# A change to a kernel

A Trainium2 kernel in raw Bass. Each change is traced through the code before it is run; then its result is given, and at the end why.

## The inputs

From the reference program:

~~~python
D_MODEL = 1024
BATCH = 1
SEQ = 512
DEPTH = 1
HEAD_DIM = 64
NSA_HEADS = 8
NSA_KV_GROUPS = 2
FOX_HEADS = 8
ROT_DIM = HEAD_DIM // 4
ROPE_THETA = 500000.0
CMP_BLOCK = 32
CMP_STRIDE = 16
SEL_BLOCK = 64
N_SEL = 8
WINDOW = 512
Q_BLOCK = 128
N_EXPERTS = 32
TOP_K = 4
D_FF = D_MODEL
SWIGLU_ALPHA = 1.702
SWIGLU_LIMIT = 7.0
MOE_BLOCK = 128
NORM_EPS = 1e-6
NEG = -1e30
FORCE_BONUS = 1e4
NSA_Q = NSA_HEADS * HEAD_DIM
NSA_KV = NSA_KV_GROUPS * HEAD_DIM
NSA_GATE = NSA_HEADS * 3
FOX_W = FOX_HEADS * HEAD_DIM
IN_SIZES = [NSA_Q, NSA_KV, NSA_KV, NSA_KV, NSA_KV, NSA_KV, NSA_KV, NSA_GATE, FOX_W, FOX_W, FOX_W, FOX_HEADS, D_MODEL, D_MODEL]
IN_COLS = sum(IN_SIZES)
IN_SPLITS = [int(v) for v in np.cumsum(IN_SIZES)[:-1]]
kernel_name = 'hybrid_nsa_fox_moe_block'
_drawn_inputs = setup_inputs
def setup_inputs(seed: int = 0) -> dict:
    key = jax.random.key(seed)
    ks = jax.random.split(key, 20)
    L, D, E, F = DEPTH, D_MODEL, N_EXPERTS, D_FF
    nrm = lambda k, shape: jax.random.normal(k, shape, jnp.float32)
    return {
        'x': nrm(ks[0], (BATCH, SEQ, D)),
        'positions': jax.random.randint(ks[1], (BATCH, 1), 0, 1024, jnp.int32) + jnp.arange(SEQ, dtype=jnp.int32)[None, :],
        'norm1_g': 1.0 + 0.02 * nrm(ks[2], (L, D)),
        'w_in': nrm(ks[3], (L, D, IN_COLS)) * D ** -0.5,
        'cmp_pos_emb': 0.1 * nrm(ks[4], (L, 2, CMP_BLOCK, HEAD_DIM)),
        'cmp_w1': nrm(ks[5], (L, 2, CMP_BLOCK * HEAD_DIM, HEAD_DIM)) * (CMP_BLOCK * HEAD_DIM) ** -0.5,
        'cmp_w2': nrm(ks[6], (L, 2, HEAD_DIM, HEAD_DIM)) * HEAD_DIM ** -0.5,
        'fox_f_bias': 2.0 + 0.5 * nrm(ks[7], (L, FOX_HEADS)),
        'w_proj_nsa': nrm(ks[8], (L, NSA_Q, D)) * NSA_Q ** -0.5,
        'w_proj_fox': nrm(ks[9], (L, FOX_W, D)) * FOX_W ** -0.5,
        'w_out': nrm(ks[10], (L, D, D)) * D ** -0.5,
        'norm2_g': 1.0 + 0.02 * nrm(ks[11], (L, D)),
        'router_w': nrm(ks[12], (L, D, E)) * D ** -0.5,
        'router_b': 0.01 * nrm(ks[13], (L, E)),
        'expert_w1': nrm(ks[14], (L, E, D, 2 * F)) * D ** -0.5,
        'expert_b1': 0.01 * nrm(ks[15], (L, E, 2 * F)),
        'expert_w2': nrm(ks[16], (L, E, F, D)) * F ** -0.5,
        'expert_b2': 0.01 * nrm(ks[17], (L, E, D)),
        'norm_f_g': 1.0 + 0.02 * nrm(ks[18], (D,)),
    }
def setup_inputs(seed=0):
    import zlib
    import numpy as np
    out = dict(_drawn_inputs(seed))
    spreads = {}
    factors = {'expert_b1': 8.0, 'expert_b2': 8.0, 'norm_f_g': 2.908}
    for name, (base, spread) in spreads.items():
        noise = np.random.default_rng([zlib.crc32(name.encode()), seed]).standard_normal(out[name].shape)
        drawn = base * np.exp(spread * noise) if base else spread * noise
        out[name] = __import__('jax').numpy.asarray(drawn.astype(out[name].dtype))
    for name, factor in factors.items():
        out[name] = (out[name] * factor).astype(out[name].dtype)
    return out
~~~

## The kernel

This version passes the check below. Parts that the changes do not touch are left out, as marked.

~~~python
from contextlib import ExitStack
import numpy as np
import concourse.bass as bass
from concourse import mybir
F32 = mybir.dt.float32
BF16 = mybir.dt.bfloat16
F16 = mybir.dt.float16
I32 = mybir.dt.int32
ALU = mybir.AluOpType
ACT = mybir.ActivationFunctionType
AX = mybir.AxisListType
P = 128
S = 512
D = 1024
NT = S // P
NK = D // P
DH = 64
NH = 8
G = 2
HPG = NH // G
CB, CS = 32, 16
NC = (S - CB) // CS + 1
ROT = DH // 4
E = 32
TOPK = 4
F = D
TG = 32
NG = 3
CAP = NG * TG
SLOTS = 576
MAX_EXTRA = (TOPK * S - 1) // (CAP + 1)
NX = 24
EPS = 1e-6
UNPLACED = 1024.0
HOT_PARTS = ((0, 4), (4, 16), (16, E))
NEG = -1e30
SCALE = DH ** -0.5
ALPHA, LIMIT = 1.702, 7.0
# ... lines 39 to 44 left out
P_LEN = 1280
PT_OFF = {0: 0, 1: 4, 3: 7, 2: 8}
# ... lines 47 to 54 left out
        self.eng, self.sem, self.n, self.turn = eng, sem, 0, 0
    def link(self, ins):
        ins.then_inc(self.sem, 1)
        self.n += 1
        self.eng.wait_ge(self.sem, self.turn + self.n)
# ... lines 60 to 73 left out
O_BANK, WORK = 6, 7
class Fills:
    def __init__(self, start, names, i=0):
        self.at = {n: start + k for k, n in enumerate(names)}
# ... lines 78 to 91 left out
def hybrid_block(nc, x, positions, norm1_g, w_in, cmp_pos_emb, cmp_w1, cmp_w2, fox_f_bias, w_proj_nsa,
                 w_proj_fox, w_out, norm2_g, router_w, router_b, expert_w1, expert_b1, expert_w2,
                 expert_b2, norm_f_g, rope_freqs, out):
    with ExitStack() as ctx:
        def sb(name, shape, dt=F32):
            return ctx.enter_context(nc.sbuf_tensor(name, shape, dt))
        def sem(name):
            return ctx.enter_context(nc.semaphore(name))
# ... lines 100 to 140 left out
        v_fox = sb("v_fox", [P, NT, P])
        pT = sb("pT", [P, 2, P_LEN])
# ... lines 143 to 146 left out
        mask = sb("mask", [P, S])
# ... lines 148 to 151 left out
        ident = sb("ident", [P, P])
# ... lines 153 to 162 left out
        lf = sb("lf", [P, 3, NT, NH])
        ones8, decay = oT_fox[0:NH, 0, :], oT_fox[0:NH, 1:3, :]
        pos_i = oT_fox[0:DH, 3, :].bitcast(I32)
        hid = pcT[:, :, :].rearrange("p a s -> p (a s)")[:, 0:3 * 2 * G * NC].rearrange(
# ... lines 167 to 170 left out
        ps = ctx.enter_context(nc.psum_tensor("ps", [P, 8, 512], F32))
        o_bank = ps[:, O_BANK, :]
        def work(b):
            return ps[:, b, :]
        def scores(h, t):
            bank, at = {3: (0, 0), 2: (1, 0), 0: (1, 384), 1: (2, 0)}[t]
# ... lines 177 to 190 left out
        dve_step = sem("dve_step")
# ... lines 192 to 200 left out
        sines = sem("sines")
# ... lines 202 to 213 stand in the diff
        scores_ready = sem("scores_ready")
# ... lines 215 to 220 left out
        pT_ready = sem("pT_ready")
        pT_free = sem("pT_free")
# ... lines 223 to 232 left out
        table_d = nc.dram_tensor("table", (S + 2, D), F32, kind="Internal").ap()
        y_d = nc.dram_tensor("y", (TOPK * S, D), F32, kind="Internal").ap()
        NOWHERE = TOPK * S
# ... lines 236 to 243 left out
        bias = pT_f[0:3 * E, 1024:1024 + 3 * D // 2].bitcast(BF16)
        b_cols = (slice(0, 2 * F), slice(2 * F, 3 * F))
        pick = pT_f[0:3 * E, 0:E * TG // 2].bitcast(BF16).rearrange("p (e m) -> p e m", e=E)
        pick_up, pick_down = (pT_f[0:3 * E, 512 + TG * n:512 + TG * (n + 1)].bitcast(BF16)
# ... lines 248 to 263 left out
        earlier, ones = (v_win[:, n, :].bitcast(F16)[:, 0:P] for n in range(2))
# ... lines 265 to 273 left out
        idx_x, idx_half, idx_quarter = (idx[:, E * n:E * n + E] for n in range(3))
# ... lines 275 to 278 left out
        row_of, row_pad = v_fox[0:CAP, 0, 0:E], v_fox[:, 0, E:3 * E]
# ... lines 280 to 287 left out
        xg = halves(oTn_f)
# ... lines 289 to 291 left out
        gt_b, up_b, sg_b, act_b = (v[:, 0:NG * 256].rearrange("p (g n) -> p g n", g=NG) for v in halves(mix_f))
# ... lines 293 to 295 left out
        hc_g, hc_u = ps[:, 0:NG, 0:256], ps[:, 0:NG, 256:512]
        y_ps = ps[:, 4:6, :].rearrange("p a b -> p (a b)")[:, 0:768]
        y_half = y_d.rearrange("a (h d) -> (a h) d", h=2)
        y_quarter = y_d.rearrange("a (h d) -> (a h) d", h=4)
        def turned_x2(u, c, end):
            return ps[:, 5 if u == 2 * NT - 1 and c >= 2 else u, c * P:end * P]
# ... lines 302 to 308 stand in the diff
        w_o_loaded = sem("w_o_loaded")
# ... lines 310 to 327 left out
        table_full = sem("table_full")
# ... lines 329 to 338 left out
        w1_used = sem("w1_used")
        w2_used = sem("w2_used")
        now_ready = sem("now_ready")
        xg_loaded = [sem("xg_loaded%d" % b) for b in range(2)]
        xT_full = sem("xT_full")
        xT_ready = sem("xT_ready")
        gt_ready = sem("gt_ready")
        hc_free = sem("hc_free")
# ... lines 347 to 357 left out
        ov_pe = sem("ov_pe")
# ... lines 359 to 365 left out
        ov_part = sem("ov_part")
        ov_done = sem("ov_done")
        glu_ready = sem("glu_ready")
        now_y_ready = sem("now_y_ready")
# ... lines 370 to 375 stand in the diff
            for t in range(NT):
# ... lines 377 to 389 left out
            def load_q(i):
                for a in range(G):
                    sp.dma_start(w_q[:, :, a * DH:(a + 1) * DH],
                                 w_in_v[:, :, bass.ds(C_Q + a * HPG * DH + i * DH, DH)]).then_inc(w_q_loaded, 16)
            def load_gate(c, b):
                for n, at in enumerate((C_GN, C_GF)):
                    sp.dma_start(w_gate[b][n], w_in_v[:, :, bass.ds(at + P * c, P)]).then_inc(w_gate_loaded[b], 16)
# ... lines 397 to 413 left out
            def load_fox(j, part):
                at = (C_FQ, C_FK, C_FV)[part]
# ... lines 416 to 462 left out
            def load_mix(c, b):
# ... lines 464 to 468 left out
                sp.dma_start(w["pf"][:, :, :], src[:, :, bass.ds(P * c, P)]).then_inc(s, 16)
# ... lines 470 to 479 left out
            for row in (0, S + 1):
                sp.dma_start(table_d[row:row + 1, :], zero_sb).then_inc(table_stored, 16)
# ... lines 482 to 494 left out
            def store_table(t):
                sp.wait_ge(x_normed, NT + t + 1)
                sp.dma_start(table_d[1 + t * P:1 + (t + 1) * P, :], xn2[:, t, :]).then_inc(table_stored, 16)
# ... lines 498 to 505 left out
            sp.wait_ge(out_full, 2 * NT)
# ... lines 507 to 512 stand in the diff
                for c in range(NK):
                    sp.wait_ge(w1_used, NK * (e - 1) + c + 1)
# ... lines 515 to 528 left out
            with sp.Fori(0, MAX_EXTRA) as o:
                with sp.If(total > o):
# ... lines 531 to 533 left out
                    sp.sem_inc(sp_took, 1)
                    sp.dma_start(over_f[0:CAP, 0:1], slots_d[bass.ds(first, CAP), :]).then_inc(ov_idx, 16)
                    for q in range(4):
                        part = slice(TG * q, TG * q + TG)
                        sp.dma_start(over_f[part, 1:2], slots_d[bass.ds(first + TG * (q // 2), TG), :]).then_inc(ov_idx, 16)
                        sp.dma_start(over_f[part, 2:3], slots_d[bass.ds(first + 2 * TG, TG), :]).then_inc(ov_idx, 16)
# ... lines 540 to 556 left out
        def _(pool):
            step = Steps(pool, pool_step)
            def take(semaphore, value):
                pool.wait_ge(semaphore, value)
                pool.sem_inc(pool_took, 1)
# ... lines 562 to 569 left out
            half = ROT // 2
# ... lines 571 to 631 left out
            for j in range(3):
                part = pick[E * j:E * (j + 1), :, :]
                pool.wait_ge(consts2, 6 + j)
                pool.affine_select(out=part, in_=part, compare_op=ALU.is_equal, fill=0.0, base=0,
                                   pattern=[[-1, E], [0, TG]], channel_multiplier=1).then_inc(consts2, 1)
# ... lines 637 to 642 stand in the diff
            def gathered(b):
                pool.indirect_dma_start(out=xg[b][0:CAP, :], out_offset=None, in_=table_d,
                                        in_offset=bass.IndirectOffsetOnAxis(ap=now_x[b][0:CAP, :], axis=0))\
                    .then_inc(xg_loaded[b], 16)
            def now_scatter(e, b):
                for cols, now in ((idx_half, now_half), (idx_quarter, now_quarter)):
                    col = cols[:, e:e + 1] if isinstance(e, int) else cols[:, bass.ds(e, 1)]
                    pool.tensor_copy(now[b], col).then_inc(now_y_ready, 1)
            def scattered(b):
                pool.indirect_dma_start(out=y_half, out_offset=bass.IndirectOffsetOnAxis(ap=now_half[b], axis=0),
                                        in_=yb[b][:, 0:512], in_offset=None, bounds_check=2 * NOWHERE - 1, oob_is_err=False)\
                    .then_inc(y_stored[b], 16)
                pool.indirect_dma_start(out=y_quarter, out_offset=bass.IndirectOffsetOnAxis(ap=now_quarter[b], axis=0),
                                        in_=yb[b][:, 512:768], in_offset=None, bounds_check=4 * NOWHERE - 1, oob_is_err=False)\
                    .then_inc(y_stored[b], 16)
# ... lines 658 to 667 stand in the diff
            for k in range(TOPK):
                pool.wait_ge(dest_ready, k + 1)
                for t in range(NT):
                    pool.indirect_dma_start(out=slots_d, out_offset=bass.IndirectOffsetOnAxis(
                        ap=dest_i[:, k, t:t + 1], axis=0), in_=slot_val[:, t, k:k + 1], in_offset=None)\
                        .then_inc(slots_stored, 16)
            pool.wait_ge(idx_ready, 4)
            def block(e, b, more, scatter):
                o = 1 - b
# ... lines 677 to 683 stand in the diff
                    take(y_ready, e)
                    picked(pick_down, e + 1, o, pick_down_ready)
                    now_scatter(e - 1, o)
                    take(now_y_ready, 2 * e)
# ... lines 688 to 706 left out
            pool.sem_inc(ov_over, 1)
            with pool.Fori(0, MAX_EXTRA) as o:
                with pool.If(total > o):
# ... lines 710 to 713 left out
                    pool.indirect_dma_start(out=xg[0][0:CAP, :], out_offset=None, in_=table_d,
                                            in_offset=bass.IndirectOffsetOnAxis(ap=now_x[0][0:CAP, :], axis=0))\
# ... lines 716 to 727 left out
        def _(act):
# ... lines 729 to 746 left out
            for c in range(0, NK, 2):
                b, n = pre("hT%d" % c)
                act.wait_ge(work_full[b], n + 1)
                act.activation(hT[:, c, :], work(b), ACT.Copy, scale=g1[:, c:c + 1]).then_inc(work_free[b], 1)
            for k, name in enumerate(("kc", "vc")):
                b, n = pre(name)
                act.wait_ge(work_full[b], n + 1)
                for g in range(G):
                    src = work(b)[g * DH:(g + 1) * DH, :]
                    act.activation(kv_c[0:DH, k, g, :], src, ACT.Copy).then_inc(act_step, 1)
                    last = act.activation(kv_c[DH:P, k, g, 0:S - 1], src[:, 1:S], ACT.Copy)
                last.then_inc(work_free[b], 1)
            for name, dst in (("ks", q_plain), ("kw", q_rope)):
                b, n = pre(name)
                act.wait_ge(work_full[b], n + 1)
                act.activation(dst[:, 0, :], work(b)[0:DH, :], ACT.Copy).then_inc(act_step, 1)
                act.activation(dst[:, 1, :], work(b)[DH:P, :], ACT.Copy).then_inc(work_free[b], 1)
                act.wait_ge(work_free[b], n + 1)
                act.sem_inc(raw_k_ready, 1)
# ... lines 766 to 769 left out
            for k in range(2):
# ... lines 771 to 773 left out
                act.activation(lf[:, 0, tt, :], src[:, :, N_VW - NH:], ACT.Copy).then_inc(act_step, 1)
                act.activation(v_win[:, tt, :], src[:, :, 0:P], ACT.Copy).then_inc(act_step, 1)
                act.activation(gates[:, :, tt].rearrange("p n t -> p t n"), src[:, :, P:N_VW - NH], ACT.Sigmoid)\
                   .then_inc(work_free[b], 1)
            def take_gate(fills, c, n, name):
                b, k = fills(name)
                dst = gate_raw[:, c, n, :] if isinstance(c, int) else \
                    gate_raw[:, bass.ds(c, 1), n, :].rearrange("p a s -> p (a s)")
                act.wait_ge(work_full[b], k + 1)
                act.activation(dst, work(b), ACT.Copy).then_inc(work_free[b], 1)
            def take_gates(c):
# ... lines 785 to 798 stand in the diff
                act.wait_ge(work_full[b], n + 1)
                act.activation(dst[0:DH, 0, :], work(b)[0:DH, :], ACT.Copy, scale=scale).then_inc(act_step, 1)
                act.activation(dst[0:DH, 1, :], work(b)[DH:P, :], ACT.Copy, scale=scale).then_inc(work_free[b], 1)
# ... lines 802 to 804 left out
            act.sem_inc(q_ready, 1)
            take_gates(3)
            def exps(u, h):
                act.wait_ge(max_ready, u + 1)
                for t in range(NT):
                    last = act.activation(probs[:, h, P_OFF[t]:P_OFF[t] + P * (t + 1)], scores(h, t), ACT.Exp,
                                          bias=ngm[:, h, t:t + 1], accum_out=sums[:, h, t:t + 1])
                    last.then_inc(probs_ready, 1)
            def norm(u, h):
                act.wait_ge(weights_ready, u + 1)
                for t in range(NT):
                    p = probs[:, h, P_OFF[t]:P_OFF[t] + P * (t + 1)]
                    act.activation(p, p, ACT.Copy, scale=wts[:, h, t:t + 1]).then_inc(normed, 1)
            act.sem_inc(half_free, 2)
            act.sem_inc(o_free, 1)
            def nsa(i, last):
                f = Fills(N_NSA_LAST, NSA_LAST) if last else Fills(N_NSA, NSA_BODY, i)
                act.wait_ge(cmp_shifted, i + 1)
                act.activation(pc[:, :, :, :], pc[:, :, :, :], ACT.Exp).then_inc(cmp_exp, 1)
# ... lines 824 to 830 left out
                if not last:
                    act.wait_ge(pool_rope, i + 3)
                    take_q(f, "q", q_plain, SCALE)
                    act.sem_inc(q_ready, 1)
# ... lines 835 to 863 left out
            def split_bias(c):
                if c == 1:
                    act.wait_ge(b_loaded, 32)
                    for n, cols in enumerate(b_cols):
                        act.activation(bias[0:E, cols], b_raw[n], ACT.Copy).then_inc(bias_hi, 1)
                elif c == 3:
                    for n in range(2):
                        act.wait_ge(bias_rest, n + 1)
                        act.activation(b_mid[n], b_raw[n], ACT.Copy).then_inc(bias_hi, 1)
                elif c == 5:
                    act.wait_ge(bias_hi, 4)
                    for n, cols in enumerate(b_cols):
                        act.activation(bias[E:2 * E, cols], b_mid[n], ACT.Copy).then_inc(bias_ready, 1)
                    for n, cols in enumerate(b_cols):
                        act.wait_ge(bias_rest, n + 3)
                        act.activation(bias[2 * E:3 * E, cols], b_raw[n], ACT.Copy).then_inc(bias_ready, 1)
# ... lines 880 to 884 left out
            for u in range(2 * NT):
                t, n = u // 2, u % 2
                half = slice(n * 512, (n + 1) * 512)
                act.wait_ge(x2_ready, u + 1)
                act.activation(junk, xs[:, t, half], ACT.Square, accum_out=ss_half[:, u:u + 1]).then_inc(squares, 1)
                act.wait_ge(x2T_full, u + 1)
                m = 4 if u < 2 * NT - 1 else 2
                act.activation(x2T[u % 2][:, 0:m, :], turned_x2(u, 0, m).rearrange("p (c m) -> p c m", c=m), ACT.Copy)\
                   .then_inc(x2T_ready, 1)
                if n:
                    act.wait_ge(mean_sq, NT + t + 1)
                    act.activation(tmp3[:, t:t + 1], ss2[:, t:t + 1], ACT.Sqrt).then_inc(root, 1)
                    act.wait_ge(rs2_ready, t + 1)
# ... lines 898 to 903 stand in the diff
            def take_y(e, b, k):
                act.wait_ge(w2_used, 4 * e + 4)
# ... lines 906 to 920 stand in the diff
            act.wait_ge(extra_ready, 1)
            for b in range(2):
                act.wait_ge(y_stored[b], 32 * E // 2)
            total = act.value_load(extra[0:1, 2 * NX:2 * NX + 1], min_val=0, max_val=MAX_EXTRA)
# ... lines 925 to 930 stand in the diff
                    act.wait_ge(ov_over, o + 1)
                    act.activation(yb[0], y_ps, ACT.Copy).then_inc(ov_act, 1)
# ... lines 933 to 938 left out
        def _(pe):
# ... lines 940 to 962 left out
            for name, at in (("kc", C_KC), ("vc", C_VC), ("ks", C_KS), ("kw", C_KW)):
                w, full = bank(pre, name)
                matmuls(w, small(at, P), lambda c: hT[:, c, :], NK).then_inc(full, 1)
# ... lines 966 to 1033 left out
            def valued(u, h, row, v, first, last):
                pe.wait_ge(pT_ready, 3 * u + 3)
                for n, kt in enumerate((0, 1, 2, 3)):
                    at = PT_OFF[kt] * P
                    ins = pe.matmul(o_bank[row:row + DH, kt * P:S], v(kt), pT[:, h, at:at + S - kt * P],
                                    start=(first and n == 0), stop=(last and n == 3))
                ins.then_inc(pT_free, 1)
# ... lines 1041 to 1122 left out
            def fox(j, last):
# ... lines 1124 to 1130 left out
                    project_fox_qk(f, 32 * j + 64)
                pe.wait_ge(o_free, PAIRS + j + 1)
# ... lines 1133 to 1139 stand in the diff
                fox(j, False)
            fox(PAIRS - 1, True)
# ... lines 1142 to 1144 left out
            pe.sem_inc(mix_used, 2)
            pe.sem_inc(mix_free, 2)
# ... lines 1147 to 1173 left out
            def count_earlier(t):
                pe.wait_ge(chosen_ready, t + 1)
                for r in range(t, NT + 1 if t == NT - 1 else t + 1):
                    last = min(r, NT - 1)
                    for s in range(last + 1):
                        ins = pe.matmul(routed(t, 1 + r - t), earlier if s == r else ones, chosen[:, s, :],
                                        start=(s == 0), stop=(s == last))
                ins.then_inc(pos_full, 1)
# ... lines 1182 to 1188 stand in the diff
                    ins = pe.matmul(table_of(e, e + 1), one_hot[:, e, :], value[:, t, e, :],
                                    start=False, stop=(t == NT - 1), skip_group_check=True)
                ins.then_inc(table_full, 1)
            for u in range(2 * NT):
                t, n = u // 2, u % 2
                for k in range(NK):
                    ins = pe.matmul(ps[:, u, :], mixT[:, k, t * P:(t + 1) * P], w_o[k][:, n * 512:(n + 1) * 512],
                                    start=(k == 0), stop=(k == NK - 1))
                    if k == NK - 1:
# ... lines 1198 to 1212 stand in the diff
            pe.wait_ge(rows_ready, 2)
# ... lines 1214 to 1220 stand in the diff
            pe.wait_ge(consts2, 9)
            def turned_x(b):
                for n in range(2):
                    for c in range(4):
                        ins = pe.transpose(ps[:, 6 + n, c * CAP:(c + 1) * CAP],
                                           xg[b][0:CAP, (4 * n + c) * P:(4 * n + c + 1) * P], ident[0:CAP, 0:CAP])
                    yield ins
            def turn_x(e, b, k):
                pe.wait_ge(xg_loaded[b], 16 * k + 16)
# ... lines 1230 to 1232 left out
                    ins.then_inc(xT_full, 1)
# ... lines 1234 to 1250 stand in the diff
                    n = q % 2
                    pe.matmul(ps[TG * q:TG * q + TG, 4, :], pick_down[:, b, :], bias[:, 2 * F + n * 512:2 * F + (n + 1) * 512],
                              start=True, stop=False, tile_position=(0, TG * q))
                for q in range(4):
                    pe.matmul(ps[TG * q:TG * q + TG, 5, 0:256], pick_down[:, b, :], bias[:, 2 * F + q * 256:2 * F + (q + 1) * 256],
                              start=True, stop=False, tile_position=(0, TG * q))
                for c in range(NK):
# ... lines 1258 to 1260 left out
                    for q in range(4):
                        at = h * D + (q % 2) * 512
                        pe.matmul(ps[TG * q:TG * q + TG, 4, :], gT[b][:, 2 * (q // 2) + h, TG * j:TG * j + TG],
                                  ring[:, NK + j, at:at + 512], start=False, stop=(c == NK - 1), tile_position=(0, TG * q))
                    for q in range(4):
                        at = h * D + q * 256
                        ins = pe.matmul(ps[TG * q:TG * q + TG, 5, 0:256], gT[b][:, 4 + h, TG * j:TG * j + TG],
                                        ring[:, NK + j, at:at + 256], start=False, stop=(c == NK - 1),
                                        tile_position=(0, TG * q))
# ... lines 1270 to 1280 left out
            def expert(e, b, k, more, before):
                pe.wait_ge(xT_ready, 2 * e + 2)
                if before:
                    pe.wait_ge(hc_free, e)
                pe.wait_ge(pick_up_ready, e + 1)
                up(b, lambda c: pe.wait_ge(slab_loaded[c], 16 * e + 16),
                   lambda c, ins: ins.then_inc(w1_used, 1))
# ... lines 1288 to 1330 left out
        def _(dve):
            step = Steps(dve, dve_step)
            def take(semaphore, value):
                dve.wait_ge(semaphore, value)
                dve.sem_inc(dve_took, 1)
            def mean_square(to, ss, eps):
                return dve.tensor_scalar(to, ss, 1.0 / D, eps, ALU.mult, ALU.add)
            def inverse_root(ss, r, t1, t2, count):
                dve.sem_inc(mean_sq, 1)
# ... lines 1340 to 1362 left out
            dve.sem_inc(angles, 1)
# ... lines 1364 to 1371 left out
                dve.wait_ge(work_free[b], n + 1)
# ... lines 1373 to 1382 stand in the diff
            b, n = pre("ffT")
# ... lines 1384 to 1402 left out
            for k, name in enumerate(("hk", "hv")):
# ... lines 1404 to 1406 left out
                z, t, a = (hid[:, m, k, :, :].rearrange("p g c -> p (g c)") for m in range(3))
                dve.tensor_scalar(z, work(b)[0:DH, 0:G * NC], hbias[:, k:k + 1], None, ALU.add).then_inc(work_free[b], 1)
                dve.wait_ge(work_free[b], n + 1)
# ... lines 1410 to 1418 stand in the diff
            dve.tensor_copy(kT_cmp[:, :, :], work(b)[0:DH, 0:G * NC].rearrange("p (g c) -> p g c", g=G))\
# ... lines 1420 to 1425 left out
            dve.sem_inc(cmp_ready, 2)
# ... lines 1427 to 1443 left out
            def take_pT(u, h):
                dve.wait_ge(pT_free, u + 1)
                at = 0
                for k, blocks in enumerate(PT_FILLS):
                    dve.wait_ge(turned_ready, 3 * u + k + 1)
                    m = len(blocks) * P
                    dve.tensor_copy(pT[:, h, at:at + m], ps[:, 3 * h + k, 0:m]).then_inc(pT_ready, 1)
                    at += m
                dve.wait_ge(pT_ready, 3 * u + 3)
                dve.sem_inc(half_free, 1)
# ... lines 1454 to 1551 left out
            def rooted(t):
# ... lines 1553 to 1558 left out
                dve.sem_inc(rs2_ready, 1)
            def choose(t):
                one = slice(t, t + 1)
                dve.wait_ge(logits_full, t + 1)
                step.link(dve.scalar_tensor_tensor(logit[:, t, :], routed(t, 0), rs2[:, one], r_bias,
                                                   ALU.mult, ALU.add))
                step.link(dve.max(top8[:, t, :], logit[:, t, :]))
                fourth = top8[:, t, TOPK - 1:TOPK]
                step.link(dve.tensor_scalar(over[:, t, :], logit[:, t, :], fourth, None, ALU.is_gt))
                step.link(dve.tensor_scalar(tied[:, t, :], logit[:, t, :], fourth, None, ALU.is_equal))
                step.link(dve.tensor_reduce(n_over[:, one], over[:, t, :], AX.X, ALU.add))
                step.link(dve.tensor_tensor_scan(run[:, t, :], one_e, tied[:, t, :], n_over[:, one], ALU.mult, ALU.add))
                step.link(dve.scalar_tensor_tensor(tied[:, t, :], run[:, t, :], float(TOPK), tied[:, t, :], ALU.is_le, ALU.mult))
                dve.tensor_tensor(chosen[:, t, :], over[:, t, :], tied[:, t, :], ALU.add).then_inc(chosen_ready, 1)
                dve.wait_ge(chosen_ready, t + 1)
                step.link(dve.tensor_tensor_scan(value[:, t, :, 1], one_e, chosen[:, t, :], tok4[:, one], ALU.mult, ALU.add))
# ... lines 1575 to 1578 left out
            def mark(t, part):
                first, end = HOT_PARTS[part] if t == NT - 1 else (0, E)
                wide = [P, end - first, CAP]
                dve.tensor_tensor(one_hot[:, first:end, :], slot_no.unsqueeze(1).broadcast_to(wide),
                                  placed_at[:, t, first:end].unsqueeze(2).broadcast_to(wide), ALU.is_equal).then_inc(hot_ready, 1)
            def take_table(part):
                first, end = ((0, HOT_PARTS[0][1]), (HOT_PARTS[0][1], E))[part]
                dve.wait_ge(table_full, NT if part == 0 else NT + 2)
                from_, rows = table_of(first, end), row_of[:, first:end]
                dve.tensor_copy(idx_x[0:CAP, first:end], from_[:, 0:2 * (end - first):2]).then_inc(idx_ready, 1)
                dve.tensor_copy(rows, from_[:, 1:2 * (end - first):2]).then_inc(rows_ready, 1)
            add_x(0)
            add_x(1)
            for t in range(NT):
                if t == NT - 1:
                    u = 2 * NT - 1
                    dve.wait_ge(x2T_full, u + 1)
# ... lines 1596 to 1604 stand in the diff
                mark(t, 0)
# ... lines 1606 to 1611 stand in the diff
            take_table(1)
            def slot_rows(to_half, to_quarter, halves_, quarters_, signal):
                dve.tensor_scalar(to_half, halves_, 2.0, half_of, ALU.mult, ALU.add).then_inc(signal, 1)
                dve.tensor_scalar(to_quarter, quarters_, 4.0, quarter_of, ALU.mult, ALU.add).then_inc(signal, 1)
            def each(v):
                return v.unsqueeze(2).broadcast_to([P, NT, E])
            def along(v):
# ... lines 1619 to 1626 stand in the diff
                for t in range(NT):
                    step.link(dve.tensor_tensor_scan(rank[:, t, :], one_e, chosen[:, t, :], 0.0, ALU.mult, ALU.add))
                for k in range(TOPK):
                    step.link(dve.scalar_tensor_tensor(hot, rank, float(k + 1), chosen, ALU.is_equal, ALU.mult))
# ... lines 1631 to 1648 left out
                wide = [1, NX, E]
# ... lines 1650 to 1659 left out
            def scaled(b, n, signal):
                dve.tensor_tensor(xT[b][:, 4 * n:4 * n + 4, :], ps[:, 6 + n, 0:4 * CAP].rearrange("p (c m) -> p c m", c=4),
                                  g2[:, 4 * n:4 * n + 4].unsqueeze(2).broadcast_to([P, 4, CAP]), ALU.mult).then_inc(signal, 1)
            def take_x(e, b):
# ... lines 1664 to 1682 stand in the diff
                    dve.tensor_copy(gT[b][:, NG * n:NG * n + NG, :].rearrange("p c m -> p (c m)"), ps[:, 6 + n, 0:NG * P])\
# ... lines 1684 to 1695 left out
            with dve.Fori(0, MAX_EXTRA) as o:
                with dve.If(total > o):
                    take(ov_over, o + 1)
                    dve.wait_ge(ov_idx, 144 * o + 144)
                    dve.tensor_scalar(now_x[0][0:CAP, :], over_f[0:CAP, 0:1], 3.0, None, ALU.add).then_inc(ov_now, 1)
                    slot_rows(now_half[0], now_quarter[0], over_f[:, 1:2], over_f[:, 2:3], ov_now)
                    dve.wait_ge(ov_now, 4 * o + 3)
                    dve.tensor_scalar(now_x[0][0:CAP, :], now_x[0][0:CAP, :], 2, None, ALU.logical_shift_right)\
                        .then_inc(ov_now, 1)
# ... lines 1705 to 1726 stand in the diff
                for k in range(TOPK):
# ... lines 1728 to 1762 left out
~~~

## The check

Each version is built for the chip and then run in the instruction-level simulator with its race detector on. The run must end, and the outputs must be finite and agree with the reference within bounds. A version can fail by a data race, a semaphore race, a deadlock, NaN or inf, wrong values, a read of memory that it has not written, or a refusal by the build. The simulator fills memory that was never written with NaN and refuses most reads of bytes that still belong to an earlier tile.

## Change 1, to the kernel above

~~~diff
--- before.py
+++ after.py
@@ -202,12 +202,10 @@
         raw_k_ready = sem("raw_k_ready")
         pool_rope = sem("pool_rope")
         rope_done = sem("rope_done")
-        lf_abs = sem("lf_abs")
-        lf_ln = sem("lf_ln")
+        arg_ready = sem("arg_ready")
+        func_ready = sem("func_ready")
         lf_ready = sem("lf_ready")
         decay_ready = sem("decay_ready")
-        hid_in = sem("hid_in")
-        hid_tanh = sem("hid_tanh")
         hid_ready = sem("hid_ready")
         cmp_ready = sem("cmp_ready")
         q_ready = sem("q_ready")
@@ -302,7 +300,8 @@
         def routed(t, n):
             return ps[:, 2 * t, n * E:(n + 1) * E]
         def table_of(e, end):
-            return ps[0:CAP, 3 if end <= HOT_PARTS[0][1] else 1, 2 * e:2 * end]
+            return ps[0:CAP, 0 if end <= HOT_PARTS[0][1] else 1, 2 * e:2 * end]
+        b_up = mask[:, :]
         def up_slab(c, j):
             return ring[:, c, :].rearrange("p (n j m) -> p n j m", n=2, j=4)[:, :, j, :]
         w_mix_loaded = [sem("w_mix_loaded%d" % b) for b in range(2)]
@@ -370,6 +369,7 @@
         pick_up_ready = sem("pick_up_ready")
         pick_down_ready = sem("pick_down_ready")
         ov_pick = sem("ov_pick")
+        b_up_ready = sem("b_up_ready")
         block = ctx.enter_context(nc.Block())
         @block.sync
         def _(sp):
@@ -507,6 +507,8 @@
             for c in range(6, NK):
                 load_slab(0, c)
             store_table(NT - 1)
+            for b in range(2):
+                sp.wait_ge(xg_loaded[b], 16)
             for c in range(NK, 12):
                 load_slab(0, c)
             def load_w1(e):
@@ -637,6 +639,10 @@
             pool.wait_ge(consts2, 9)
             pool.wait_ge(idx_ready, 1)
             pool.wait_ge(table_stored, 16 * (NT + 3))
+            for b in range(2):
+                pool.indirect_dma_start(out=xg[b][0:CAP, :], out_offset=None, in_=table_d,
+                                        in_offset=bass.IndirectOffsetOnAxis(ap=idx_x[0:CAP, b:b + 1], axis=0))\
+                    .then_inc(xg_loaded[b], 16)
             def now_gather(e, b):
                 col = idx_x[:, e:e + 1] if isinstance(e, int) else idx_x[:, bass.ds(e, 1)]
                 pool.tensor_copy(now_x[b][0:CAP, :], col[0:CAP, :]).then_inc(now_ready, 1)
@@ -658,10 +664,6 @@
             def picked(to, e, b, signal):
                 row = pick[:, e, :] if isinstance(e, int) else pick[:, bass.ds(e, 1), :].rearrange("p a m -> p (a m)")
                 pool.tensor_copy(to[:, b, :], row).then_inc(signal, 1)
-            for b in range(2):
-                now_gather(b, b)
-                pool.wait_ge(now_ready, b + 1)
-                gathered(b)
             picked(pick_up, 0, 0, pick_up_ready)
             for b in range(2):
                 picked(pick_down, b, b, pick_down_ready)
@@ -677,7 +679,7 @@
                 take(xT_full, 2 * e + 2)
                 if more:
                     now_gather(e + 2, b)
-                    take(now_ready, e + 3)
+                    take(now_ready, e + 1)
                     gathered(b)
                 picked(pick_up, e + 1, o, pick_up_ready)
                 if scatter:
@@ -785,14 +787,14 @@
                 take_gate(pre, c, 0, "gn%d" % c)
                 take_gate(pre, c, 1, "gf%d" % c)
             take_gates(0)
-            act.wait_ge(lf_abs, 1)
-            act.activation(lf[:, 1, :, :], lf[:, 1, :, :], ACT.Exp, scale=-1.0).then_inc(lf_ln, 1)
-            act.wait_ge(lf_abs, 2)
-            act.activation(lf[:, 1, :, :], lf[:, 1, :, :], ACT.Ln).then_inc(lf_ln, 1)
+            act.wait_ge(arg_ready, 1)
+            act.activation(lf[:, 1, :, :], lf[:, 1, :, :], ACT.Exp, scale=-1.0).then_inc(func_ready, 1)
+            act.wait_ge(arg_ready, 2)
+            act.activation(lf[:, 1, :, :], lf[:, 1, :, :], ACT.Ln).then_inc(func_ready, 1)
             take_gates(1)
             for k in range(2):
-                act.wait_ge(hid_in, k + 1)
-                act.activation(hid[:, 1, k, :, :], hid[:, 1, k, :, :], ACT.Tanh).then_inc(hid_tanh, 1)
+                act.wait_ge(arg_ready, k + 3)
+                act.activation(hid[:, 1, k, :, :], hid[:, 1, k, :, :], ACT.Tanh).then_inc(func_ready, 1)
             take_gates(2)
             def take_q(fills, name, dst, scale):
                 b, n = fills(name)
@@ -898,6 +900,9 @@
                     act.activation(xn2[:, t, :], xs[:, t, :], ACT.Copy, scale=rs2[:, t:t + 1]).then_inc(x_normed, 1)
             act.wait_ge(shifted, 1)
             act.activation(expd, expd, ACT.Exp).then_inc(expd_ready, 1)
+            def take_b_up(e):
+                act.wait_ge(w1_used, NK * e + 1)
+                act.activation(b_up, ps[:, NG, :], ACT.Copy).then_inc(b_up_ready, 1)
             def sigmoid(e):
                 act.wait_ge(gt_ready, e + 1)
                 act.activation(sg_b, gt_b, ACT.Sigmoid, scale=ALPHA).then_inc(sg_ready, 1)
@@ -906,15 +911,17 @@
                 if not (isinstance(k, int) and k == 0):
                     act.wait_ge(y_stored[b], 32 * k)
                 act.activation(yb[b], y_ps, ACT.Copy).then_inc(y_ready, 1)
-            sigmoid(0)
-            sigmoid(1)
-            take_y(0, 0, 0)
-            sigmoid(2)
-            take_y(1, 1, 0)
+            for e in range(3):
+                take_b_up(e)
+                sigmoid(e)
+                if e:
+                    take_y(e - 1, e - 1, 0)
             with act.Fori(0, (E - 4) // 2) as i:
                 for b in range(2):
+                    take_b_up(2 * i + b + 3)
                     sigmoid(2 * i + b + 3)
                     take_y(2 * i + b + 2, b, i + 1)
+            take_b_up(E - 1)
             sigmoid(E - 1)
             take_y(E - 2, 0, E // 2 - 1)
             take_y(E - 1, 1, E // 2 - 1)
@@ -925,6 +932,8 @@
             act.sem_inc(ov_act, 2)
             with act.Fori(0, MAX_EXTRA) as o:
                 with act.If(total > o):
+                    act.wait_ge(ov_pe, 4 * o + 2)
+                    act.activation(b_up, ps[:, NG, :], ACT.Copy).then_inc(b_up_ready, 1)
                     act.wait_ge(ov_dve, 4 * o + 2)
                     act.activation(sg_b, gt_b, ACT.Sigmoid, scale=ALPHA).then_inc(ov_act, 1)
                     act.wait_ge(ov_pe, 4 * o + 4)
@@ -1133,7 +1142,14 @@
                 pe.wait_ge(fox_v_ready, 2 * j + 2)
                 for h in range(2):
                     turned(u + h, h)
-                    valued(u + h, h, h * DH, lambda kt: v_fox[:, kt, h * DH:(h + 1) * DH], True, True)
+                pe.wait_ge(pT_ready, 3 * u + 6)
+                for kt in range(NT):
+                    at = PT_OFF[kt] * P
+                    for h in range(2):
+                        ins = pe.matmul(o_bank[h * DH:(h + 1) * DH, kt * P:S], v_fox[:, kt, h * DH:(h + 1) * DH],
+                                        pT[:, h, at:at + S - kt * P], start=(kt == 0), stop=(kt == NT - 1))
+                        if kt == NT - 1:
+                            ins.then_inc(pT_free, 1)
                 if not last:
                     project_fox_v(f, 16 * j + 32)
             with pe.Fori(0, PAIRS - 1) as j:
@@ -1182,7 +1198,7 @@
             def fill_table(t, part):
                 pe.wait_ge(hot_ready, t + part + 1)
                 if t == 0:
-                    for bank_ in (1, 3):
+                    for bank_ in range(2):
                         pe.matmul(ps[0:CAP, bank_, 0:2 * E], one_hot[:, 0, :], no_value, start=True, stop=False,
                                   skip_group_check=True)
                 for e in range(*(HOT_PARTS[part] if t == NT - 1 else (0, E))):
@@ -1198,15 +1214,14 @@
                         ins.then_inc(out_full, 1)
                     if u and k == 1:
                         turn_x2(u - 1)
+                    if u >= 3 and n and k == 1:
+                        count_earlier(t - 1)
                     if u and k == 4:
                         route(u - 1)
-                    if u >= 3 and n and k == 5:
-                        count_earlier(u // 2 - 1)
-                    if u >= 4 and not n and k == 5:
-                        fill_table(u // 2 - 2, 0)
+                    if u >= 3 and n and k == 6:
+                        fill_table(t - 1, 0)
             turn_x2(2 * NT - 1)
             route(2 * NT - 1)
-            fill_table(NT - 2, 0)
             count_earlier(NT - 1)
             for part in range(len(HOT_PARTS)):
                 fill_table(NT - 1, part)
@@ -1214,7 +1229,7 @@
             for at in range(2):
                 for q in range(4):
                     g = q // 2 if at == 0 else 2
-                    ins = pe.matmul(ps[TG * q:TG * q + TG, 3, at * E:(at + 1) * E], ident[0:CAP, TG * g:TG * g + TG], row_of,
+                    ins = pe.matmul(ps[TG * q:TG * q + TG, 4, at * E:(at + 1) * E], ident[0:CAP, TG * g:TG * g + TG], row_of,
                                     start=True, stop=True, tile_position=(0, TG * q))
             ins.then_inc(table_full, 1)
             pe.wait_ge(bias_ready, 4)
@@ -1234,17 +1249,16 @@
             def wide(c):
                 return c.rearrange("p (n m) -> p n m", n=2)
             def up(b, loaded, used):
-                for g in range(NG):
-                    for j in range(4):
-                        cols = bias[:, 0:2 * F].rearrange("p (n j m) -> p n j m", n=2, j=4)[:, :, j, :]
-                        pe.matmul(wide(ps[TG * j:TG * j + TG, g, :]), pick_up[:, b, :], cols, start=True, stop=False,
-                                  tile_position=(0, TG * j))
+                for j in range(4):
+                    cols = bias[:, 0:2 * F].rearrange("p (n j m) -> p n j m", n=2, j=4)[:, :, j, :]
+                    pe.matmul(wide(ps[TG * j:TG * j + TG, NG, :]), pick_up[:, b, :], cols, start=True, stop=True,
+                              tile_position=(0, TG * j))
                 for c in range(NK):
                     loaded(c)
                     for g in range(NG):
                         for j in range(4):
                             ins = pe.matmul(wide(ps[TG * j:TG * j + TG, g, :]), xT[b][:, c, TG * g:TG * g + TG], up_slab(c, j),
-                                            start=False, stop=(c == NK - 1), tile_position=(0, TG * j))
+                                            start=(c == 0), stop=(c == NK - 1), tile_position=(0, TG * j))
                     used(c, ins)
             def down(b, loaded, used):
                 for q in range(4):
@@ -1373,10 +1387,10 @@
             step.link(dve.tensor_tensor(lf[:, 0, :, :], lf[:, 0, :, :],
                                         f_bias[:, :].unsqueeze(1).broadcast_to([P, NT, NH]), ALU.add))
             dve.scalar_tensor_tensor(lf[:, 1, :, :], lf[:, 0, :, :], -1.0, lf[:, 0, :, :], ALU.mult, ALU.max)\
-               .then_inc(lf_abs, 1)
-            dve.wait_ge(lf_ln, 1)
-            dve.tensor_scalar(lf[:, 1, :, :], lf[:, 1, :, :], 1.0, None, ALU.add).then_inc(lf_abs, 1)
-            dve.wait_ge(lf_ln, 2)
+               .then_inc(arg_ready, 1)
+            dve.wait_ge(func_ready, 1)
+            dve.tensor_scalar(lf[:, 1, :, :], lf[:, 1, :, :], 1.0, None, ALU.add).then_inc(arg_ready, 1)
+            dve.wait_ge(func_ready, 2)
             dve.scalar_tensor_tensor(lf[:, 2, :, :], lf[:, 0, :, :], 0.0, lf[:, 1, :, :], ALU.min, ALU.subtract)\
                .then_inc(lf_ready, 1)
             dve.wait_ge(consts, 6)
@@ -1410,9 +1424,9 @@
                 step.link(dve.tensor_tensor(t, z, z, ALU.mult))
                 c1 = float(np.sqrt(2 / np.pi))
                 step.link(dve.tensor_scalar(t, t, 0.044715 * c1, c1, ALU.mult, ALU.add))
-                dve.tensor_tensor(t, t, z, ALU.mult).then_inc(hid_in, 1)
+                dve.tensor_tensor(t, t, z, ALU.mult).then_inc(arg_ready, 1)
                 step.link(dve.tensor_scalar(a, z, 0.5, None, ALU.mult))
-                dve.wait_ge(hid_tanh, k + 1)
+                dve.wait_ge(func_ready, k + 3)
                 dve.scalar_tensor_tensor(z, t, 1.0, a, ALU.add, ALU.mult).then_inc(hid_ready, 1)
             b, n = pre("kcmp")
             dve.wait_ge(work_full[b], n + 1)
@@ -1596,9 +1610,9 @@
                     dve.tensor_copy(x2T[u % 2][:, 2:4, :], turned_x2(u, 2, 4).rearrange("p (c m) -> p c m", c=2))\
                        .then_inc(x2T_ready, 1)
                 rooted(t)
+                choose(t)
                 if t < NT - 1:
                     add_x(2 * t + 2)
-                choose(t)
                 place(t)
                 if t:
                     dve.wait_ge(table_full, t)
@@ -1606,6 +1620,8 @@
                 if t < NT - 1:
                     add_x(2 * t + 3)
             take_table(0)
+            for b in range(2):
+                dve.wait_ge(xg_loaded[b], 16)
             mark(NT - 1, 1)
             mark(NT - 1, 2)
             step.link(dve.tensor_copy(count[0:1, :], routed(NT - 1, 2)[0:1, :]))
@@ -1619,8 +1635,8 @@
                 return v.unsqueeze(1).broadcast_to([P, NT, E])
             def after_first():
                 dve.wait_ge(table_full, NT + 3)
-                step.link(dve.tensor_scalar(row_pad, ps[:, 3, 0:2 * E], 0.5, float(NOWHERE + 1), ALU.is_lt, ALU.mult))
-                step.link(dve.tensor_tensor(row_pad, row_pad, ps[:, 3, 0:2 * E], ALU.add))
+                step.link(dve.tensor_scalar(row_pad, ps[:, 4, 0:2 * E], 0.5, float(NOWHERE + 1), ALU.is_lt, ALU.mult))
+                step.link(dve.tensor_tensor(row_pad, row_pad, ps[:, 4, 0:2 * E], ALU.add))
                 slot_rows(idx_half, idx_quarter, row_pad[:, 0:E], row_pad[:, E:2 * E], idx_ready)
                 step.link(dve.scalar_tensor_tensor(dest, chosen, UNPLACED, placed_at, ALU.mult, ALU.add))
                 step.link(dve.tensor_tensor(dest, dest, along(e_base), ALU.add))
@@ -1664,19 +1680,28 @@
                 for n in range(2):
                     dve.wait_ge(xT_full, 2 * e + n + 1)
                     scaled(b, n, xT_ready)
-            def clip():
-                yield dve.tensor_scalar(gt_b, hc_g, LIMIT, None, ALU.min)
-                yield dve.tensor_scalar(up_b, hc_u, LIMIT, -LIMIT, ALU.min, ALU.max)
+            def biased(to, half, n):
+                return dve.tensor_tensor(to, half, b_up[:, 256 * n:256 * n + 256].unsqueeze(1).broadcast_to([P, NG, 256]), ALU.add)
+            def clip_gate():
+                return dve.tensor_scalar(gt_b, gt_b, LIMIT, None, ALU.min)
+            def clip_up():
+                return dve.tensor_scalar(up_b, up_b, LIMIT, -LIMIT, ALU.min, ALU.max)
             def expert(e, b, more):
                 dve.wait_ge(w1_used, NK * e + NK)
-                for ins, signal in zip(clip(), (gt_ready, hc_free)):
-                    ins.then_inc(signal, 1)
+                dve.wait_ge(b_up_ready, e + 1)
+                biased(gt_b, hc_g, 0).then_inc(glu_ready, 1)
+                dve.wait_ge(glu_ready, 4 * e + 1)
+                clip_gate().then_inc(gt_ready, 1)
+                biased(up_b, hc_u, 1).then_inc(glu_ready, 1)
+                dve.wait_ge(glu_ready, 4 * e + 2)
+                clip_up().then_inc(glu_ready, 1)
+                dve.wait_ge(glu_ready, 4 * e + 3)
+                dve.sem_inc(hc_free, 1)
                 if more:
                     take_x(e + 1, 1 - b)
                 dve.wait_ge(sg_ready, e + 1)
                 dve.tensor_tensor(sg_b, sg_b, gt_b, ALU.mult).then_inc(glu_ready, 1)
-                dve.wait_ge(glu_ready, e + 1)
-                dve.wait_ge(hc_free, e + 1)
+                dve.wait_ge(glu_ready, 4 * e + 4)
                 dve.scalar_tensor_tensor(act_b, up_b, 1.0, sg_b, ALU.add, ALU.mult).then_inc(act_ready, 1)
                 for n in range(2):
                     dve.wait_ge(gT_full, 2 * e + n + 1)
@@ -1705,22 +1730,26 @@
                     dve.wait_ge(ov_pe, 4 * o + 1)
                     for n in range(2):
                         scaled(0, n, ov_part)
-                    dve.wait_ge(ov_part, 7 * o + 2)
+                    dve.wait_ge(ov_part, 9 * o + 2)
                     dve.sem_inc(ov_dve, 1)
                     dve.wait_ge(ov_pe, 4 * o + 2)
-                    for ins in clip():
-                        ins.then_inc(ov_part, 1)
-                    dve.wait_ge(ov_part, 7 * o + 4)
+                    dve.wait_ge(b_up_ready, E + o + 1)
+                    for n, (to, half) in enumerate(((gt_b, hc_g), (up_b, hc_u))):
+                        biased(to, half, n).then_inc(ov_part, 1)
+                    dve.wait_ge(ov_part, 9 * o + 4)
+                    clip_gate().then_inc(ov_part, 1)
+                    clip_up().then_inc(ov_part, 1)
+                    dve.wait_ge(ov_part, 9 * o + 6)
                     dve.sem_inc(ov_dve, 1)
                     dve.wait_ge(ov_act, 2 * o + 3)
                     dve.tensor_tensor(sg_b, sg_b, gt_b, ALU.mult).then_inc(ov_part, 1)
-                    dve.wait_ge(ov_part, 7 * o + 5)
+                    dve.wait_ge(ov_part, 9 * o + 7)
                     dve.scalar_tensor_tensor(act_b, up_b, 1.0, sg_b, ALU.add, ALU.mult).then_inc(ov_dve, 1)
                     dve.wait_ge(ov_pe, 4 * o + 3)
                     for n in range(2):
                         dve.tensor_copy(gT[0][:, NG * n:NG * n + NG, :].rearrange("p c m -> p (c m)"), ps[:, 6 + n, 0:NG * P])\
                             .then_inc(ov_part, 1)
-                    dve.wait_ge(ov_part, 7 * o + 7)
+                    dve.wait_ge(ov_part, 9 * o + 9)
                     dve.sem_inc(ov_dve, 1)
             def summed(t):
                 dve.wait_ge(rows_loaded[t], 32)
~~~

### Trace

1. Hunks in order.
 - `lf_abs`/`lf_ln`/`hid_in`/`hid_tanh` become `arg_ready`/`func_ready`.
 - `table_of` moves its low part from bank 3 to bank 0. `b_up` names `mask`; `b_up_ready` is new.
 - SP waits for `xg_loaded[0..1]` before slabs 8..11.
 - Pool gathers blocks 0 and 1 straight from `idx_x`. The `now_ready` target falls from e+3 to e+1.
 - ACT uses the merged semaphores, gains `take_b_up`, loops e = 0..2, and copies the bias in the overflow path.
 - PE: fox value matmuls alternate heads; table clearing uses banks 0 and 1; counting and filling move; rows go to bank 4; up-bias goes to bank 3 once, with `start=(c == 0)` on banks 0..2.
 - DVE: merged semaphores, `choose` before `add_x`, a wait on `xg_loaded`, bank 4 reads, `biased` with separate clips, `glu_ready` four per expert, `ov_part` nine per overflow trip.

2. Merged semaphores. DVE raises `arg_ready` to 1 (abs) and, after `func_ready` 1, to 2. It waits for `func_ready` 2 before going on to hid. Hid k=0 raises 3, `dve.wait_ge(func_ready, k + 3)` waits for 3, and k=1 raises 4. ACT waits 1, 2, 3, 4 and raises 1, 2, 3, 4. Each count has one possible source, so the old pairs are reproduced.

3. Fox. Can `turned(u + 1, 1)` run before any value product of u? `take_pT` waits `pT_free, u + 1` on two halves of `pT`; this count only makes sense with two initial credits, whose line is left out. The copies of head 1's transposes then need value products up to u-1, not u. The wait `3 * u + 6` equals 3(u+1)+3, so both halves are copied.
 Head 0 writes partitions 0..63 and head 1 writes 64..127 of bank 6. The Trainium skill's PSUM page makes the zero region bank by quadrant, so the second `start=True` clears quadrants 2 and 3 only and cannot damage head 0's sum. Each head posts `pT_free` at kt=3; matmuls complete in program order by the TensorE page. Counts remain one per head.

4. Routing, bank 0. Does the table destroy `routed(0, n)`, also in bank 0? The first clearing matmul is in `fill_table(0, 0)`, behind `hot_ready` 1. `mark(0)` needs `placed_at`, made by `place(0)` after `choose(0)` has read the logits. `table_of` columns 0..7 serve e=0..3 and bank 1 serves the rest; clearing covers 64 columns in each. No later `routed(0, ...)` read is printed. Bank 1's output and transpose of u=1 were consumed before `route(1)` finished.

5. Routing, order. At u=3: k=1 `turn_x2(2)` needs `add_x(2)`, now behind `choose(0)`, whose logits end with `route(1)` at u=2, k=4. `count_earlier(0)` then needs `chosen_ready` 1, and k=6 fill needs `mark(0)`, which needs that count; DVE reaches `mark(0)` before `add_x(3)`.
 Middle, u=5: `choose(1)` needs `route(3)` at u=4; `place(1)` needs the count at u=5, k=1; `mark(1)` needs `table_full` 1, from u=3.
 Last, u=7: `choose(2)` needs `route(5)` at u=6, and `mark(2)` needs `table_full` 2, from u=5. After the loop, `count_earlier(3)` and three parts follow; t=3 needs `table_full` 3, from u=7. No cycle.

6. First gathers. `take_table(0)` writes `idx_x` columns 0..3 and posts `idx_ready`; Pool waits for 1, and columns 0 and 1 are used. DVE's `take_table(1)` and `slot_rows` write other columns only after both `xg_loaded` waits. The dtype of `idx` is declared in left-out lines; `slot_rows` targets either `idx_half` or `now_half[0]`, and the latter serves as a DMA offset, which is consistent with integers. A column offset of this form already occurs in `dest_i[:, k, t:t+1]`.
 Can the SP wait deadlock? All printed `table_stored` increments precede it; six are printed against a wait for NT+3 = 7, so one increment stands in left-out lines, whose place cannot be read. `take_table(0)` needs no slab. DVE's wait sits after posting `idx_ready`, and Pool needs nothing later from DVE. The second gather into either half follows `xT_full`, after PE has consumed the first, so 16 is met by the first gather alone.
 For `block(0)`, `now_gather(2)` is the first printed `now_ready` increment: 1 = e+1; `block(29)` gives 30. Column 4 and above are covered by `idx_ready` 4.

7. Bank 4 for rows. Could `down(0)` overwrite them before `after_first` reads? The call of `after_first` and the call order of `down` are left out. `after_first` reads bank 4 into `row_pad`, linked, before posting the last two `idx_ready`. Pool waits for 4 before `block`, which issues `picked(pick_up, 1, ...)`. PE `expert(1)` waits `pick_up_ready` 2. The ACT order `take_b_up(1)`, `sigmoid(1)`, `take_y(0, ...)` fits a pipeline in which `down(0)` follows `up(1)`; under that order the read is ordered first. The old contents of bank 4, `routed(2)`, were consumed before `rows_ready` 2.

8. Up bias. Every `pick_up` column holds the same one-hot, so partition 32j+m of bank 3 holds slab j's bias whatever the token, as each of the three groups needs. Columns 0..255 are gate and 256..511 are up, matching `biased`. Each bank and quadrant in 0..2 has one `start` at c=0 covering all 512 columns, so nothing stale is added.
 `take_b_up(e)` waits 8e+1, after the bias matmuls by completion order; ACT reads bank 3 while PE is in 0..2. `biased` has one PSUM input, one SBUF input, and fp32 `mask` as the second.

9. Reuse of bank 3 and `b_up`. PE `expert(e)` waits `hc_free` e. DVE raises it after `glu_ready` 4(e-1)+3, so both `biased` reads are complete, and they followed `b_up_ready`. Thus PE cannot rewrite bank 3 early, and ACT, behind the next `w1_used`, cannot rewrite `b_up` early. Per expert: gate 1, up 2, clip 3, product 4; last expert ends at 128. Gate clipping reaches the product through `gt_ready` and `sg_ready`. ACT covers e=0..2, then 3..30 in 14 trips, then 31; its new wait is earlier than the sigmoid's.
 `mask` was an attention buffer; any other alias is in left-out lines.

10. Overflow. `ov_part` gains 2+2+2+1+2 = 9, with waits at 2, 4, 6, 7, 9; at o=1 they are 11, 13, 15, 16, 18. `b_up_ready` is 32 after the experts, so E+o+1 = 33 is the first copy. ACT's copy waits `ov_pe` 4o+2 and DVE follows it; the next trip's bias lies behind ACT's later work and DVE's `ov_dve`. No mismatch.

11. Weighing. Counts and bank lifetimes close on printed lines, and no fault was found. The riskiest access is the `after_first` read of bank 4, guarded by `pool.wait_ge(idx_ready, 4)` and `pe.wait_ge(pick_up_ready, e + 1)`, given the call order that the ACT sequence suggests. Residual doubt is that order, the seventh `table_stored` increment and any alias of `mask`. The forecast is a pass.

Verdict before the run: it passes the check (chance of passing: 80 in 100).

### Result

The version passed the check. It also gave the right result on a Trainium2 chip.

## Why change 1 passed

A near version failed with a data race:

~~~text
PsumBankConflict: PSUM bank conflict (core 0): PE WRITE(ps) and the earlier DVE READ(ps) both use PSUM bank 3, partitions 0-31, and nothing orders them: the earlier instruction is DVE instruction #576 and engine PE is only synchronized with DVE instructions through #575.
Prior Instruction I-5477 : DVE TensorScalarPtr wait:S[table_full]>=7 out=[dt.float32@v_fox_set+32:[[512, 128], [1, 64]]] in=[dt.float32@ps_set+1536:[[4096, 128], [1, 64]], 0.5, 2049] op0=AluOpType.is_lt reverse0=False op1=AluOpType.mult reverse1=False apply_transpose=False is_tensor_scalar_addr=False is_scalar_tensor_tensor=False is_tensor_tensor_scan=False negate_second_output=False  update:S[dve_step]++1
[cut]
~~~

From that version to this one:

~~~diff
--- before.py
+++ after.py
@@ -1230,5 +1230,5 @@
                 for q in range(4):
                     g = q // 2 if at == 0 else 2
-                    ins = pe.matmul(ps[TG * q:TG * q + TG, 3, at * E:(at + 1) * E], ident[0:CAP, TG * g:TG * g + TG], row_of,
+                    ins = pe.matmul(ps[TG * q:TG * q + TG, 4, at * E:(at + 1) * E], ident[0:CAP, TG * g:TG * g + TG], row_of,
                                     start=True, stop=True, tile_position=(0, TG * q))
             ins.then_inc(table_full, 1)
@@ -1636,6 +1636,6 @@
             def after_first():
                 dve.wait_ge(table_full, NT + 3)
-                step.link(dve.tensor_scalar(row_pad, ps[:, 3, 0:2 * E], 0.5, float(NOWHERE + 1), ALU.is_lt, ALU.mult))
-                step.link(dve.tensor_tensor(row_pad, row_pad, ps[:, 3, 0:2 * E], ALU.add))
+                step.link(dve.tensor_scalar(row_pad, ps[:, 4, 0:2 * E], 0.5, float(NOWHERE + 1), ALU.is_lt, ALU.mult))
+                step.link(dve.tensor_tensor(row_pad, row_pad, ps[:, 4, 0:2 * E], ALU.add))
                 slot_rows(idx_half, idx_quarter, row_pad[:, 0:E], row_pad[:, E:2 * E], idx_ready)
                 step.link(dve.scalar_tensor_tensor(dest, chosen, UNPLACED, placed_at, ALU.mult, ALU.add))
~~~

The place most easily broken is the reuse of a PSUM bank for the row numbers. The change sends the up bias to `ps[TG * j:TG * j + TG, NG, :]`, and `NG` is 3.

In the near version the rows also sat in bank 3. Its message names the first read in `after_first`: offset 1536 is 3 × 512, `v_fox` +32 is `row_pad`, 2049 is `NOWHERE + 1`, and the wait of 7 is `NT + 3`. PE knew DVE only through #575, while this read is #576. The PE write is not printed; it is likely expert 0's bias matmul with j=0. The printed waits before it, `xT_ready` 2 and `pick_up_ready` 1, do not stand for that read, and `hc_free` at e=0 asks for nothing.

The passing version puts the rows in `ps[..., 4, ...]`, which `up` never writes. The next printed writer of bank 4 is `down`. The linked reads precede the last two of four `idx_ready` increments; `pool.wait_ge(idx_ready, 4)` precedes `block`, whose first trip posts `pick_up_ready` 2, awaited by `expert(1)`. That orders `down(0)` if it follows `up(1)`, a call order not printed.

The rule comes from the message and the Trainium skill's PSUM page: two engines on one bank and quadrant must be ordered.

The trace in hindsight. The forecast was right. Step 7 decided it: it asked who next writes bank 4 and found the `idx_ready` to `pick_up_ready` chain, though it guessed the call order of `down` and `after_first`.

Step 6 is false in "six are printed" and "one increment stands in left-out lines": the printed calls give three `table_stored` increments, two from the rows loop and one from `store_table(NT - 1)`. The wait needs seven, so four are left out.

Step 8 is false in "the same one-hot": `pick` keeps an entry in each of three 32-row parts, so a column selects three bias rows.

Step 3's initial credits rested on left-out lines. The simulator's pass settles the doubts on `down`'s order, `table_stored` and `mask` for that run; the chip's right result was reported separately.

To carry over. When a change gives a matmul a new PSUM bank, list the other engines' last reads and writes of that bank, and check that the first trip's waits, not only the steady loop's, order the write after them.
